# A change to a kernel

A Trainium2 kernel in raw Bass. Each change is traced through the code before it is run; then its result is given, and at the end why.

## The inputs

From the reference program:

~~~python
D_MODEL = 1024
BATCH = 1
SEQ = 256
DEPTH = 1
N_MOD = 6
EPS = 1e-6
GM_CHUNK = 128
GM_HEAD = 128
GM_GROUPS = D_MODEL // GM_HEAD
GM_WIDTH = GM_GROUPS * GM_HEAD
SSM_INNER = 2 * D_MODEL
SSM_HEAD_DIM = 64
SSM_HEADS = SSM_INNER // SSM_HEAD_DIM
SSM_GROUPS = 8
SSM_STATE = 128
SSM_CONV = 4
SSM_CHUNK = 128
CONV_DIM = SSM_INNER + 2 * SSM_GROUPS * SSM_STATE
D_FF = 4 * D_MODEL
IN_SIZES = (GM_WIDTH, GM_WIDTH, SSM_INNER, CONV_DIM, SSM_HEADS, D_MODEL, D_MODEL)
IN_WIDTH = sum(IN_SIZES)
DEPTH_2 = 2
N_MIXERS = 3
D_FF_2 = 2816
LN_EPS = 1e-5
DEEPNORM_ALPHA = (2 * DEPTH_2) ** 0.25
DEEPNORM_BETA = (8 * DEPTH_2) ** -0.25
A_HEADS = 8
A_HEAD_DIM = D_MODEL // A_HEADS
MOBA_BLOCK = 256
MOBA_TOPK = 3
MOBA_Q_CHUNK = 32
REL_BUCKETS = 32
REL_MAX_EXACT = REL_BUCKETS // 2
REL_MAX_DIST = 128
POOL_WINDOWS = (2, 4, 8, 16)
POOL_GROUP = D_MODEL // len(POOL_WINDOWS)
C_HEADS = 4
C_HEAD_DIM = D_MODEL // C_HEADS
C_CONV = 4
C_CHUNK = 64
_drawn_inputs = setup_inputs
def setup_inputs(seed=0):
    out = dict(first_inputs(seed))
    for name, value in second_inputs(seed + 1).items():
        if name != "x":
            out[name + "_2"] = value
    return out
def setup_inputs(seed=0):
    import zlib
    import numpy as np
    out = dict(_drawn_inputs(seed))
    spreads = {}
    factors = {'b_mod': 3.4,
     'gm_norm_w': 22.004,
     'gm_bs': 4.761,
     'conv_b': 8.0,
     'd_skip': 6.682,
     'ssm_norm_w': 6.571,
     'rel_bias_2': 4.799}
    for name, (base, spread) in spreads.items():
        noise = np.random.default_rng([zlib.crc32(name.encode()), seed]).standard_normal(out[name].shape)
        drawn = base * np.exp(spread * noise) if base else spread * noise
        out[name] = jnp.asarray(drawn.astype(out[name].dtype))
    for name, factor in factors.items():
        out[name] = (out[name] * factor).astype(out[name].dtype)
    return out
~~~

## The kernel

This version passes the check below. Parts that the changes do not touch are left out, as marked.

~~~python
import concourse.bass as bass
from concourse import mybir
from contextlib import ExitStack
F32 = mybir.dt.float32
F32R = mybir.dt.float32r
ACT = mybir.ActivationFunctionType
ALU = mybir.AluOpType
AX = mybir.AxisListType
P = 128
T = 256
TT = T // P
D = 1024
KD = D // P
CHUNK = 512
PANEL = 4 * CHUNK
BANKS = 4
# ... lines 17 to 21 left out
HEADS = 8
# ... lines 23 to 25 left out
HP = 64
# ... lines 27 to 29 left out
MASKED = -1e30
BIAS_COLS = 2 * T
STAGES = (
# ... lines 33 to 41 left out
INDEX = {s[0]: n for n, s in enumerate(STAGES)}
# ... lines 43 to 57 left out
FIRST_GROUP = [sum(s[2] for s in STAGES[:n]) for n in range(len(STAGES) + 1)]
PANELS = FIRST_PANEL[-1]
COLS, _at = {}, 0
for _name, _n in (("b_mod", 48), ("gm_norm", 8), ("conv_b", 32), ("conv_w", 32 * CONV), ("ssm_norm", 16),
                  ("final", 8), ("ln_g", 48), ("ln_b", 48), ("pool_scale", 8), ("d_skip", 16)):
    COLS[_name] = _at
    _at += _n
NCOLS = _at
def two_blocks(nc, panels, x_in, c_in, cols_in, heads_in, ws_in, bs_in, wdt_in, rel_in, onehot_in, inv_in,
               skew, out):
    ctx = ExitStack()
    with ctx:
        def sb(name, shape, dt=F32, stack=ctx):
            return stack.enter_context(nc.sbuf_tensor(name, shape, dt))
# ... lines 72 to 74 left out
        ev = sb("ev", [P, 2, BANKS, T])
        XS = sb("XS", [P, KD, 2, T])
        st = sb("st", [P, 4, T])
        part = sb("part", [P, 2, T])
        ident = sb("ident", [P, P])
        ident_r = sb("ident_r", [32, 32], F32R)
        ones = sb("ones", [P, P])
        mean_w = sb("mean_w", [P, P])
        gmean_w = sb("gmean_w", [P, P])
        cols = sb("cols", [P, NCOLS])
        tiny = sb("tiny", [P, 2])
# ... lines 86 to 89 left out
        v_t = sb("v_t", [P, KD, T], F32, phase)
# ... lines 91 to 110 left out
        z_t = sb("z_t", [P, 16, T], F32, phase)
        tri = sb("tri", [P, P], F32, phase)
# ... lines 113 to 118 left out
        cb = sb("cb", [P, 2, 3 * P], F32, phase)
        dtv = sb("dtv", [P, 5, TT, 32], F32, phase)
        ea = sb("ea", [P, 32], F32, phase)
        cum_r = sb("cum_r", [32, 2, T], F32R, phase)
# ... lines 123 to 147 left out
        pu = sb("pu", [P, KD, T], F32, pooling)
# ... lines 149 to 156 left out
        banks = ctx.enter_context(nc.psum_tensor("banks", [P, 2 * BANKS, CHUNK], F32))
# ... lines 158 to 161 left out
        corrected, summed, activated = sem("corrected"), sem("summed"), sem("activated")
        posted, operand_hi, operand_lo = sem("posted"), sem("operand_hi"), sem("operand_lo")
        bank_done, bank_corr, bank_sum, bank_x = (sem(f"bank_{n}") for n in ("done", "corrected", "summed", "x"))
        act_step = sem("act_step")
        vec_step = sem("vec_step")
        S = {n: sem(n) for n in (
            "x_loaded params_loaded c_loaded late_loaded consts_ready c_silu c_hi c_lo c_zero mod_cols mod_ready "
            "squares stat_sums stat_var stat_root stat_mean norm_part norm_centred norm_y norm_hi norm_lo norm_x ident_r_ready "
            "sgu_vn sgu_vt sgu_vcopy sgu_mix sgu_y sgu_hi sgu_lo ws_masked "
            "wdt_hi wdt_lo dt_raw dt_corr dt_y dt_exp dt_one dt_ln dt_ea dt_a cum_done cum_got cum_hi cum_lo "
            "cb_done cb_copied cb_masked xt_done xdt_done row_done seg_done exp_done m_done y_done y_skip "
            "y_gated y_sq y_sums y_var y_root y_f y_hi y_lo "
            "rel_loaded rel_masked rev_done rev_copied rev_stored near_loaded "
            "vt_done v_copied s_done s_biased s_max conv_first conv_tap tiny_set p_exp p_norm pt_done pt_copied o_done o_copied o_hi o_lo "
            "pool_hi pool_lo pool_f inv_loaded x_stored").split()}
        block = ctx.enter_context(nc.Block())
        xb = XS[:, :, 0, :]
        conv_w = cols[:, COLS["conv_w"]:COLS["conv_w"] + 32 * CONV].rearrange("p (g n) -> p g n", n=BANKS * CONV)
        conv_b = cols[:, COLS["conv_b"]:COLS["conv_b"] + 32].rearrange("p (g b) -> p g b", b=BANKS)
        sq = XS[:, :, 1, :]
        ev8 = ev[:, :, :, :].rearrange("p a b t -> p (a b) t")
        def decay(n):
            flat = ev[:, :, :, :].rearrange("p a b t -> p (a b t)")
            return flat[:, n % 2 * 6 * P:(n % 2 + 1) * 6 * P]
# ... lines 186 to 192 left out
        def by_group(t):
            return t.rearrange("p (g b) t -> p g b t", b=BANKS)
# ... lines 195 to 223 left out
        def run(eng, s, split, take_up):
            kb, n = STAGES[s][1:3]
            if kb == 8:
                def body(g, u, turn):
                    split(*ahead(s, g, u, turn, 0))
                    last = isinstance(g, int) and g == n - 1
                    if last:
                        take_up(s, g, (FIRST_GROUP[s] + u) % 2)
                    split(*ahead(s, g, u, turn, 1))
                    if not last:
                        take_up(s, g, (FIRST_GROUP[s] + u) % 2)
                groups(eng, s, body)
                return
            for q in range(FIRST_PANEL[s], FIRST_PANEL[s + 1]):
                a = q + SPLIT
                last = q == FIRST_PANEL[s + 1] - 1
                if a < PANELS and not last:
                    split(a, a % RAW, a % SPLIT, a // RAW)
                for g in range(n):
                    if through(s, g) == q + 1:
                        take_up(s, g, (FIRST_GROUP[s] + g) % 2)
                if a < PANELS and last:
                    split(a, a % RAW, a % SPLIT, a // RAW)
        @block.sync
        def _(sp):
            sp.dma_start(cols[:, :], cols_in).then_inc(S["params_loaded"], 16)
# ... lines 250 to 269 left out
        def _(pool):
            pool.memset(c_r[:, :, :].bitcast(F32), 0.0).then_inc(S["c_zero"], 1)
            pool.memset(ident[:, :], 0.0).then_inc(S["consts_ready"], 1)
            pool.memset(ones[:, :], 1.0).then_inc(S["consts_ready"], 1)
            pool.memset(mean_w[:, :], 1.0 / D).then_inc(S["consts_ready"], 1)
            pool.memset(gmean_w[:, :], 1.0 / T).then_inc(S["consts_ready"], 1)
            pool.memset(tri[:, :], 1.0).then_inc(S["consts_ready"], 1)
            pool.wait_ge(S["consts_ready"], 5)
            pool.affine_select(out=ident[:, :], in_=ident[:, :], compare_op=ALU.not_equal, fill=1.0,
                               base=0, pattern=[[-1, P]], channel_multiplier=1).then_inc(S["consts_ready"], 1)
            pool.affine_select(out=tri[:, :], in_=tri[:, :], compare_op=ALU.is_ge, fill=0.0,
                               base=0, pattern=[[1, P]], channel_multiplier=-1).then_inc(S["consts_ready"], 1)
# ... lines 282 to 286 left out
            pool.affine_select(out=ws[:, :, :], in_=ws[:, :, :], compare_op=ALU.is_ge, fill=0.0, base=0,
                               pattern=[[0, KD], [1, P]], channel_multiplier=-1).then_inc(S["ws_masked"], 1)
            pool.wait_ge(S["ws_masked"], 1)
            pool.memset(rel[32:33, :], MASKED).then_inc(S["rel_masked"], 1)
            pool.dma_start(rel[0:32, :], rel_in).then_inc(S["rel_loaded"], 16)
            pool.dma_start(onehot[:, :], onehot_in).then_inc(S["rel_loaded"], 16)
            pool.wait_ge(S["rev_copied"], HEADS)
# ... lines 294 to 300 stand in the diff
                    both = cb[:, g % 2, :].rearrange("p (a i) -> p a i", i=P)[:, 0:3:2, :]
# ... lines 302 to 318 stand in the diff
                        .then_inc(S["y_lo"], 1)
            pool.wait_ge(panel_used, FIRST_PANEL[INDEX["out"]])
            row = HEADS * BIAS_COLS - 1
            skewed = skew.rearrange("q n -> (q n)")[P - 1:P - 1 + P * row].rearrange("(q n) -> q n", n=row)
            for h in range(HEADS):
                pool.dma_start(near[:, h, :], skewed[:, h * BIAS_COLS:h * BIAS_COLS + T]).then_inc(S["near_loaded"], 16)
            def add_first_group(n):
                k = n - 2
                pool.wait_ge(posted, before("posted", INDEX[NORMED[k]]) + 1)
# ... lines 328 to 336 left out
            pool.wait_ge(panel_used, FIRST_PANEL[INDEX["ff1"]])
            pool.dma_start(inv[:, :, :], inv_in).then_inc(S["inv_loaded"], 16)
            add_first_group(3)
            for i in range(6):
# ... lines 341 to 346 left out
                for m in range(KD if i < 5 else 0):
                    pool.wait_ge(S["norm_lo"], KD * (3 + i) + m + 1)
                    at = COLS["ln_b"] + KD * i + m
# ... lines 350 to 352 left out
        def _(pe):
            def products(group_u, panel_slot, operand, k, starts, stops, chunks=range(4), ready=None, each=None):
# ... lines 355 to 357 left out
                for b, c in order:
                    acc = banks[:, BANKS * group_u + b, :]
                    at = c * CHUNK + b * P
# ... lines 361 to 396 left out
            def operand_of(name, blocks):
                return lambda k: pe.wait_ge(operand_lo, before("operand", INDEX[name]) + -(-k // blocks))
# ... lines 399 to 430 left out
            def stats(n, mean, stage=None):
                b = stat_bank(stage)
                to = banks[:, b, :] if mean else banks[:, b, T:2 * T]
                first = BANKS - 1 if stage in NORMED else 0
                for m in range(first, KD):
                    if stage in NORMED and m == first:
                        pe.wait_ge(S["norm_part"], 3 * NORMED.index(stage) + 3)
                        both = part[:, :, :]
                    else:
                        pe.wait_ge(S["squares"], KD * n + m + 1)
                        both = XS[:, m, :, :]
# ... lines 442 to 450 left out
            pe.wait_ge(S["consts_ready"], 7)
# ... lines 452 to 461 left out
            pe.wait_ge(summed, 4)
# ... lines 463 to 465 left out
            for name in ("v", "gate_a", "gate_b"):
                stage_k8(name, H)
# ... lines 468 to 475 stand in the diff
                if m % 2:
                    last.then_inc(S["sgu_vt"], 1)
            pe.wait_ge(S["ws_masked"], 1)
            for m in range(KD):
                if m % 2 == 0:
                    pe.wait_ge(S["sgu_vcopy"], m // 2 + 1)
                for t in range(TT):
                    to = banks[:, (5, 6, 7, 0)[m // 2], (m % 2 * TT + t) * P:(m % 2 * TT + t + 1) * P]
                    pe.matmul(to, v_nat[:, m, t, :], ws[:, m, :], start=True, stop=False)
                    last = pe.matmul(to, ones[0:1, :], bs[0:1, m * P:m * P + P], start=False, stop=True)
                if m % 2:
                    last.then_inc(S["sgu_mix"], 1)
# ... lines 488 to 497 stand in the diff
                    last = pe.matmul(acc[:, 0:32], H[:, k, 1, t * P:t * P + P], wdt_r[:, k, 0, :],
                                     start=False, stop=k == KD - 1)
# ... lines 500 to 511 stand in the diff
            rest = INDEX["mod_rest"]
            def rest_columns(g):
                pe.wait_ge(summed, FIRST_GROUP[rest] + g + 1)
                mod_columns(mod_tail, banks[:, 1, 3 * P + 4 * g:3 * P + 4 * g + 4], 4)
            def scores_and_tokens(g):
                if g:
                    pe.wait_ge(S["cb_copied"], g)
                pe.matmul(banks[:, 1, 0:T], B[:, g, 0:P], C[:, g, :], start=True, stop=True)
                pe.matmul(banks[:, 1, T:3 * P], B[:, g, P:T], C[:, g, P:T], start=True, stop=True)\
                    .then_inc(S["cb_done"], 1)
                if g:
                    pe.wait_ge(S["xdt_done"], 2 * g)
                for t in range(TT):
                    for m in range(2):
                        last = pe.transpose(banks[:, 2, (2 * t + m) * P:(2 * t + m + 1) * P],
                                            xbc[:, 2 * g + m, t * P:t * P + P], ident[:, :])
# ... lines 528 to 534 stand in the diff
                    pe.matmul(banks[:, 3 + n % 2, r * T:r * T + T], pick, cum_r[:, 0, :], start=True, stop=False)
                    last = pe.matmul(banks[:, 3 + n % 2, r * T:r * T + T], pick, cum_r[:, 1, :], start=False, stop=True)
                last.then_inc(S["row_done"], 1)
            def head_outputs(n):
                g = n // 2
                pe.wait_ge(S["m_done"], n + 1)
                pe.wait_ge(S["xdt_done"], 2 * (g + 1))
                if n >= 2:
                    pe.wait_ge(S["y_skip"], n - 1)
                m_of = decay(n)
                for r in range(2):
                    to = banks[HP * r:HP * r + HP, 5 + n % 2, 0:T]
# ... lines 547 to 550 left out
                last.then_inc(S["y_done"], 1)
            def group_sums(g):
                pe.wait_ge(S["y_sq"], 2 * (g + 1))
                if g:
                    pe.wait_ge(S["y_var"], g)
                for m in range(2):
                    last = pe.matmul(banks[:, 7, 0:T], gmean_w[:, :], sq[:, 2 * (g % 2) + m, :],
                                     start=m == 0, stop=m == 1)
# ... lines 559 to 564 stand in the diff
                if n < pairs and n % 2 == 0:
                    scores_and_tokens(n // 2)
                if n < pairs:
                    decay_rows(n)
                    if n % 2 and n > 1:
                        pe.wait_ge(S["cb_copied"], n // 2 + 1)
# ... lines 571 to 576 left out
            pe.wait_ge(S["cb_copied"], SSM_GROUPS)
# ... lines 578 to 593 left out
            pe.wait_ge(summed, FIRST_GROUP[INDEX["att_out"]])
# ... lines 595 to 600 left out
            def att_scores(h):
                if h >= 2:
                    pe.wait_ge(S["s_max"], h - 1)
                to = banks[:, 4 + h % 2, :]
# ... lines 605 to 634 left out
            feed_forward(2)
            stage_k8("pool_in", H, norm_block(norm[0] - 2))
# ... lines 637 to 645 stand in the diff
                    acc = banks[:, BANKS * ((FIRST_GROUP[s] + m // 4) % 2) + m % 4, :]
                    pe.matmul(acc, w_hi[:, FIRST_PANEL[s] % SPLIT, at:at + P], pair, start=k == 0, stop=False)
                    last = pe.matmul(acc[:, 0:T], w_lo[:, FIRST_PANEL[s] % SPLIT, at:at + P], pair[:, 0:T],
# ... lines 649 to 655 left out
        def _(act):
            def split(q, r, sl, turn):
                act.wait_ge(loaded[r], 16 * turn + 16)
                need(act, panel_used, q - SPLIT + 1)
                for half in range(2):
                    w = slice(half * PANEL // 2, (half + 1) * PANEL // 2)
                    act.activation(w_hi[:, sl, w], raw[:, r, w], ACT.Copy).then_inc(panel_hi, 1)
# ... lines 663 to 693 left out
            def stage(name, post):
                def take_up(s, g, G):
                    if STAGES[s][3] != "mod":
                        correction(s, g, G)
                    post(s, g, G)
                run(act, INDEX[name], split, take_up)
            def nothing(s, g, G):
                pass
            def activate_into(func, dest):
                def post(s, g, G):
                    act.wait_ge(summed, FIRST_GROUP[s] + g + 1)
                    act.activation(by_group(dest[:, :, :])[:, g, :, :], ev[:, G, :, :], func).then_inc(activated, 1)
                return post
# ... lines 707 to 711 left out
            def conv_first_tap(s, g, G):
                act.wait_ge(summed, FIRST_GROUP[s] + g + 1)
# ... lines 714 to 717 left out
            def conv_silu(s, g, G):
                act.wait_ge(posted, before("posted", s) + g + 1)
                act.activation(by_group(xbc[:, :, :])[:, g, :, :], ev[:, G, :, :], ACT.Silu).then_inc(activated, 1)
            def round_into(dest, blocks=BANKS):
                view = dest[:, :, 0, :].rearrange("p (g b) t -> p g b t", b=blocks)
                def post(s, g, G):
                    act.wait_ge(posted, before("posted", s) + g + 1)
                    act.activation(view[:, g, :, :], ev[:, G, 0:blocks, :], ACT.Copy).then_inc(operand_hi, 1)
                return post
            def glu_post(s, g, G):
                act.wait_ge(summed, FIRST_GROUP[s] + g + 1)
                act.activation(ev[:, G, 0:2, :], ev[:, G, 0:2, :], ACT.Silu).then_inc(activated, 1)
# ... lines 730 to 739 left out
            def root(n):
                load_table(ACT.Sqrt)
                act.wait_ge(S["stat_var"], n + 1)
                act.activation(st[:, 1, :], st[:, 1, :], ACT.Sqrt).then_inc(S["stat_root"], 1)
# ... lines 744 to 752 left out
            act.activation(c_s[:, :], c_f[:, :], ACT.Silu).then_inc(S["c_silu"], 1)
            act.wait_ge(S["c_silu"], 1)
            act.wait_ge(S["c_zero"], 1)
            act.activation(c_r[:, :, 0], c_s[:, :], ACT.Copy).then_inc(S["c_hi"], 1)
            split(0, 0, 0, 0)
            split(1, 1, 1, 0)
            def start_work(s, g, G):
                if g == 0:
                    act.wait_ge(S["x_loaded"], 16)
                    for half in range(2):
                        act.activation(by_group(sq)[:, half, :, :], by_group(xb)[:, half, :, :], ACT.Square)\
                            .then_inc(S["squares"], BANKS)
                    return
                for h in range(*((0, 2), (2, 5), (5, 8))[g - 1]):
                    act.wait_ge(S["rev_done"], h + 1)
                    act.activation(rev[:, h, :], banks[:, 1 + h % 2, :], ACT.Copy).then_inc(S["rev_copied"], 1)
            stage("mod_norm", start_work)
            act.wait_ge(S["consts_ready"], 7)
            act.activation(ident_r[:, :], ident[0:32, 0:32], ACT.Copy).then_inc(S["ident_r_ready"], 1)
            root(0)
            norm_rounded(0, ev8, mod[:, 0:8])
            stage("u", activate_into(ACT.Gelu_apprx_tanh, u_t))
            stage("v", v_post)
            act.wait_ge(S["rev_stored"], 16)
            stage("gate_a", activate_into(ACT.Sigmoid, gate_a))
            stage("gate_b", activate_into(ACT.Sigmoid, gate_b))
            root(1)
            for j in range(4):
                act.wait_ge(S["sgu_vt"], j + 1)
                act.activation(v_nat[:, 2 * j:2 * j + 2, :, :].rearrange("p m t d -> p (m t d)"),
                               banks[:, 1 + j, :], ACT.Copy).then_inc(S["sgu_vcopy"], 1)
# ... lines 784 to 800 left out
            conv_body(1, 1, None)
            with act.Fori(1, n // 2) as turn:
# ... lines 803 to 821 stand in the diff
                    g = n // 2
                    act.wait_ge(S["cb_done"], g + 1)
                    if g >= 2:
# ... lines 825 to 832 stand in the diff
                    m = n - 2
                    act.wait_ge(S["y_gated"], m + 1)
# ... lines 835 to 846 stand in the diff
            stage("branch_ssm", round_into(MX))
            stage("out", squares_post)
# ... lines 849 to 855 left out
            def layer_norm(last=False):
                root(norms[0] + 1)
                if not last:
                    at = COLS["ln_b"] + KD * (norms[0] - 3)
# ... lines 860 to 873 left out
            for h in range(HEADS + 4):
# ... lines 875 to 880 left out
                if 2 <= h < HEADS + 2:
# ... lines 882 to 885 left out
                    act.activation(probs_t[:, m % 2, :], banks[:, 6, 0:3 * P], ACT.Copy).then_inc(S["pt_copied"], 1)
                if h >= 4:
                    m = h - 4
                    act.wait_ge(S["o_copied"], m + 1)
                    act.activation(H[:, m, 0, :], o_t[:, m % 2, :], ACT.Copy).then_inc(S["o_hi"], 1)
            stage("att_out", squares_post)
            layer_norm()
# ... lines 893 to 901 stand in the diff
            layer_norm()
            feed_forward(3, last=True)
        @block.vector
        def _(vec):
            steps = [0]
            def step(ins):
                steps[0] += 1
                ins.then_inc(vec_step, 1)
                vec.wait_ge(vec_step, steps[0])
# ... lines 911 to 913 left out
            def split(q, r, sl, turn):
                for half in range(2):
                    w = slice(half * PANEL // 2, (half + 1) * PANEL // 2)
                    vec.wait_ge(panel_hi, 2 * q + half + 1)
                    vec.tensor_tensor(w_lo[:, sl, w], raw[:, r, w], w_hi[:, sl, w], ALU.subtract).then_inc(panel_lo, 1)
            def take_sum(s, g, G, dest=None):
                vec.wait_ge(corrected, before("corrected", s) + g + 1)
                to = ev[:, G, :, :] if dest is None else dest
                vec.tensor_tensor(to, banks[:, BANKS * G:BANKS * G + BANKS, 0:T], ev[:, G, :, :], ALU.add)\
                    .then_inc(summed, 1)
            def own_sum(s, g):
                vec.wait_ge(summed, FIRST_GROUP[s] + g + 1)
            def bank_post(s, g, G, b, new_x):
# ... lines 927 to 932 left out
                vec.tensor_tensor(e, banks[:, BANKS * G + b, 0:T], e, ALU.add).then_inc(summed if last else bank_sum, 1)
# ... lines 934 to 938 left out
            def stage(name, post, dest=None):
                def take_up(s, g, G):
                    if STAGES[s][3] == "mod":
                        vec.wait_ge(panel_used, through(s, g))
                        vec.tensor_copy(dest[0:2, g, :], banks[0:2, BANKS * G, :]).then_inc(summed, 1)
                        return
                    take_sum(s, g, G, None if dest is None else by_group(dest[:, :, :])[:, g, :, :])
                    post(s, g, G)
                run(vec, INDEX[name], split, take_up)
            def nothing(s, g, G):
# ... lines 949 to 987 left out
            def gate_post(s, g, G):
                own_sum(s, g)
                a = by_group(gate_a[:, :, :])[:, g, :, :]
                vec.tensor_tensor(a, a, ev[:, G, :, :], ALU.mult).then_inc(posted, 1)
            def mix_post(s, g, G):
# ... lines 993 to 995 left out
                vec.tensor_tensor(e, e, by_group(gate_a[:, :, :])[:, g, :, :], ALU.add).then_inc(posted, 1)
                lo_into(MX[:, :, :, :])(s, g, G)
            def scale_post(s, g, G):
                own_sum(s, g)
                for b in range(BANKS):
                    at = COLS["pool_scale"] + BANKS * g + b
# ... lines 1002 to 1004 left out
            def variance(n, mean, eps, stage=None):
                vec.wait_ge(S["stat_sums"], n + 1)
                b = stat_bank(stage)
                if mean:
                    vec.tensor_copy(st[:, 0, :], banks[:, b, 0:T]).then_inc(S["stat_mean"], 1)
                    vec.wait_ge(S["stat_mean"], n - 3)
                    step(vec.tensor_tensor(st[:, 3, :], st[:, 0, :], st[:, 0, :], ALU.mult))
                    step(vec.tensor_tensor(st[:, 1, :], banks[:, b, T:2 * T], st[:, 3, :], ALU.subtract))
                    vec.tensor_scalar(st[:, 1, :], st[:, 1, :], 0.0, eps, ALU.max, ALU.add).then_inc(S["stat_var"], 1)
                else:
                    vec.tensor_scalar(st[:, 1, :], banks[:, b, T:2 * T], eps, None, ALU.add).then_inc(S["stat_var"], 1)
# ... lines 1016 to 1023 stand in the diff
                        vec.wait_ge(S["norm_centred"], KD * (k - 3) + m + 1)
                    vec.scalar_tensor_tensor(dest[:, m, :], xb[:, m, :], scale[:, m:m + 1], st[:, 2, :], ALU.mult,
                                             ALU.mult).then_inc(S["norm_y"], 1)
                def lo(m):
                    vec.wait_ge(S["norm_hi"], KD * k + m + 1)
                    if bias is None:
                        ins = vec.tensor_tensor(H[:, m, 1, :], dest[:, m, :], H[:, m, 0, :], ALU.subtract)
                    else:
                        ins = vec.scalar_tensor_tensor(H[:, m, 1, :], dest[:, m, :], bias[:, m:m + 1], H[:, m, 0, :],
# ... lines 1033 to 1052 left out
            vec.tensor_tensor(c_r[:, :, 1], c_s[:, :], c_r[:, :, 0], ALU.subtract).then_inc(S["c_lo"], 1)
# ... lines 1054 to 1061 left out
            stage("u", nothing)
            stage("v", nothing)
            stage("gate_a", nothing)
# ... lines 1065 to 1078 stand in the diff
                    vec.wait_ge(S["sgu_mix"], j + 1)
                    mixed = banks[:, (5, 6, 7, 0)[j], :].rearrange("p (m t) -> p m t", m=2)
                    vec.tensor_tensor(ev8[:, two, :], mixed, u_t[:, two, :], ALU.mult).then_inc(S["sgu_y"], 1)
                if j:
                    two = slice(2 * j - 2, 2 * j)
# ... lines 1084 to 1088 left out
            def conv_post(s, g, G):
                own_sum(s, g)
                vec.wait_ge(S["conv_first"], g + 1)
                for tap in range(1, CONV):
                    if tap > 1:
                        vec.wait_ge(S["conv_tap"], (CONV - 2) * g + tap - 1)
                    for b in range(BANKS):
                        w = conv_w[:, g, CONV * b + tap:CONV * b + tap + 1]
                        last = vec.scalar_tensor_tensor(ev[:, G, b, :], pad[:, b, tap:tap + T], w, ev[:, G, b, :],
                                                        ALU.mult, ALU.add)
                    last.then_inc(S["conv_tap"] if tap < CONV - 1 else posted, 1)
            def conv_take_up(s, g, G):
                vec.wait_ge(posted, before("posted", s) + g)
# ... lines 1102 to 1113 stand in the diff
            vec.wait_ge(S["dt_exp"], 1)
            vec.tensor_scalar(scratch, scratch, 1.0, None, ALU.add).then_inc(S["dt_one"], 1)
            vec.wait_ge(S["dt_ln"], 1)
            step(vec.scalar_tensor_tensor(dt_v, y_v, 0.0, scratch, ALU.max, ALU.add))
            vec.wait_ge(S["dt_ea"], 1)
# ... lines 1119 to 1128 stand in the diff
            rest = INDEX["mod_rest"]
            for n in range(pairs + 5):
                if n < pairs and n % 2 == 0:
                    g = n // 2
                    vec.wait_ge(S["xt_done"], g + 1)
                    if g >= 2:
                        vec.wait_ge(S["y_done"], 2 * (g - 1))
                    for t in range(TT):
                        vec.tensor_tensor(xdt(g, t).rearrange("p (h d) -> p h d", h=4),
# ... lines 1138 to 1153 stand in the diff
                    vec.wait_ge(S["y_done"], m + 1)
                    vec.scalar_tensor_tensor(xbc[:, m, :], xbc[:, m, :], cols[:, at:at + 1],
                                             banks[:, 5 + m % 2, 0:T], ALU.mult, ALU.add).then_inc(S["y_skip"], 1)
                if n >= 4 and n % 2 == 0 and n < pairs + 4:
# ... lines 1158 to 1166 stand in the diff
                        vec.scalar_tensor_tensor(xbc[:, m, :], xbc[:, m, :], cols[:, at:at + 1], st[:, 2 + g % 2, :],
                                                 ALU.mult, ALU.mult).then_inc(S["y_f"], 1)
                if n < pairs and n % 2:
# ... lines 1170 to 1173 left out
                    vec.tensor_copy(mod_tail, banks[0:2, 0, :]).then_inc(summed, 1)
# ... lines 1175 to 1189 left out
            def layer_norm(stage_name, i, last=False):
                k = norms[0]
                at = KD * i
# ... lines 1193 to 1204 left out
            for h in range(HEADS + 5):
                if h < HEADS:
# ... lines 1207 to 1219 left out
                    vec.tensor_scalar(sm[:, h, 2:4], sm[:, h, 0:2], -1.0, None, ALU.mult).then_inc(S["s_max"], 1)
# ... lines 1221 to 1234 left out
                if h >= 5:
                    m = h - 5
                    vec.wait_ge(S["o_hi"], m + 1)
                    vec.tensor_tensor(H[:, m, 1, :], o_t[:, m % 2, :], H[:, m, 0, :], ALU.subtract)\
                        .then_inc(S["o_lo"], 1)
            stage_x("att_out", deep_x, norms[0] - 3)
# ... lines 1241 to 1248 stand in the diff
                    mark(vec.tensor_copy(pw[:, w, b, 0:reach], src[:, b, 0:reach]))
                    step(vec.tensor_tensor(pw[:, w, b, reach:T], src[:, b, reach:T], src[:, b, 0:T - reach], ALU.add))
                    src, reach = pw[:, w, :, :], 2 * reach
                vec.wait_ge(S["inv_loaded"], 16)
                edge = max(WINDOWS)
                both = (2 * g, 2 * g + 1)
                for w in both:
                    b = slice(2 * w, 2 * w + 2)
                    mark(vec.tensor_tensor(pooled[:, b, 0:edge], pw[:, w, b, 0:edge],
                                           inv[:, w, :].unsqueeze(1).to_broadcast([P, 2, edge]), ALU.mult))
                    step(vec.scalar_tensor_tensor(pooled[:, b, edge:T], pw[:, w, b, edge:T], 1.0 / WINDOWS[w],
                                                  pu[:, b, edge:T], ALU.mult, ALU.subtract))
# ... lines 1261 to 1270 stand in the diff
            stage_x("pool_out", deep_x, norms[0] - 3)
            layer_norm("pool_out", 4)
            feed_forward(3, 5, last=True)
def kernel(**inputs):
    import numpy as np
# ... lines 1276 to 1278 left out
    def chunks(w):
        k, n = w.shape
        return w.reshape(k // P, P, n // CHUNK, CHUNK).transpose(2, 0, 1, 3).reshape(-1, P, CHUNK)
    def glu_chunks(w):
        k, n = w.shape
        return chunks(w.reshape(k, 2, n // 2 // T, T).transpose(0, 2, 1, 3).reshape(k, n))
    w_in, w_mod = f["w_in"][0], f["w_mod"][0]
    u, v, z, xbc, dt, ga, gb = np.split(w_in, np.cumsum([D, D, 2 * D, 4 * D, SSM_HEADS, D])[:], axis=1)
    gu, down = f["ffn_w_gu_2"], f["ffn_w_down_2"]
    a_in, b_in = f["a_w_in_2"][0], f["b_w_in_2"][0]
    grouped = f["b_w_group_2"][0].reshape(4, 2, P, T).transpose(0, 2, 1, 3).reshape(4, P, CHUNK)
    stream = np.concatenate([
        chunks(w_mod[:, :2 * D]), chunks(u), chunks(v), chunks(ga), chunks(gb), chunks(f["w_branch_gm"][0]),
        chunks(xbc), chunks(z), chunks(w_mod[:, 2 * D:]), chunks(f["w_branch_ssm"][0]), chunks(f["w_out"][0]),
# ... lines 1293 to 1299 stand in the diff
    conv_w = f["conv_w"][0].reshape(CONV, 32, P).transpose(2, 1, 0).reshape(P, 32 * CONV)
    cols = np.concatenate([
# ... lines 1302 to 1304 left out
        columns(np.repeat(f["d_skip"][0], HP))], axis=1)
# ... lines 1306 to 1311 left out
    tokens = np.arange(1, 17, dtype=np.float32)
# ... lines 1313 to 1334 left out
~~~

## The check

Each version is built for the chip and then run in the instruction-level simulator with its race detector on. The run must end, and the outputs must be finite and agree with the reference within bounds. A version can fail by a data race, a semaphore race, a deadlock, NaN or inf, wrong values, a read of memory that it has not written, or a refusal by the build. The simulator fills memory that was never written with NaN and refuses most reads of bytes that still belong to an earlier tile. The race detector takes semaphore waits and drains, with what follows from them, as order. Queue order serves between TensorE's matmuls and transposes, except in the row-tile case below; on another engine it does not order a compute instruction's write after an earlier compute instruction's read, whatever the distance. It also counts as data races, when nothing orders them, two engines on one PSUM bank and 32-partition quadrant, reads included; two matmuls from different row tiles of one tiling mode into one bank and quadrant; and two Pool instructions in which different Q7 cores both read or both write the same 16 partitions, the cores being counted from each operand's start partition. A wait on an engine's compute instruction covers its earlier compute instructions. Most reads of SBUF or PSUM bytes last written under another tensor's name are refused, padding included.

## Change 1, to the kernel above

~~~diff
--- before.py
+++ after.py
@@ -294,7 +294,7 @@
             pool.dma_start(skew.rearrange("q (h t) -> q h t", t=BIAS_COLS), rev[:, :, :]).then_inc(S["rev_stored"], 16)
             pool.wait_ge(S["rev_stored"], 16)
             pairs = 2 * SSM_GROUPS
-            for n in range(pairs + 5):
+            for n in range(pairs + 6):
                 if n < pairs and n % 2 == 0:
                     g = n // 2
                     pool.wait_ge(S["cb_copied"], g + 1)
@@ -302,17 +302,18 @@
                     pool.affine_select(out=both, in_=both, compare_op=ALU.is_ge, fill=0.0, base=0,
                                        pattern=[[0, 2], [1, P]], channel_multiplier=-1).then_inc(S["cb_masked"], 1)
                 if n < pairs:
-                    pool.wait_ge(S["exp_done"], n + 1)
+                    pool.wait_ge(S["exp_done"], 4 * (n + 1))
                     pool.wait_ge(S["cb_masked"], n // 2 + 1)
                     two = decay(n).rearrange("p (r i) -> p r i", r=2)
-                    pool.tensor_tensor(two, two, cb[:, n // 2 % 2, :].unsqueeze(1).to_broadcast([P, 2, 3 * P]),
-                                       ALU.mult).then_inc(S["m_done"], 1)
+                    pool.scalar_tensor_tensor(two, two, 1.0, cb[:, n // 2 % 2, :].unsqueeze(1)
+                                              .to_broadcast([P, 2, 3 * P]), ALU.min, ALU.mult)\
+                        .then_inc(S["m_done"], 1)
                 if 2 <= n < pairs + 2:
                     m = n - 2
                     pool.wait_ge(S["y_skip"], m + 1)
                     pool.tensor_tensor(xbc[:, m, :], xbc[:, m, :], z_t[:, m, :], ALU.mult).then_inc(S["y_gated"], 1)
-                if n >= 6 and n % 2 == 0:
-                    g = (n - 6) // 2
+                if n >= 8 and n % 4 in (0, 1):
+                    g = (n - 7) // 2
                     two = slice(2 * g, 2 * g + 2)
                     pool.wait_ge(S["y_hi"], g + 1)
                     pool.tensor_tensor(YB[:, two, 1, :], xbc[:, two, :], YB[:, two, 0, :], ALU.subtract)\
@@ -468,8 +469,7 @@
             pe.wait_ge(summed, FIRST_GROUP[INDEX["branch_gm"]])
             stats(1, False)
             for m in range(KD):
-                if m % 4 == 0:
-                    pe.wait_ge(S["sgu_vn"], m // 4 + 1)
+                pe.wait_ge(S["sgu_vn"], m + 1)
                 for t in range(TT):
                     last = pe.transpose(banks[:, 1 + m // 2, (m % 2 * TT + t) * P:(m % 2 * TT + t + 1) * P],
                                         v_t[:, m, t * P:t * P + P], ident[:, :])
@@ -488,10 +488,10 @@
             stage_k8("branch_gm", YA, lambda k: pe.wait_ge(S["sgu_lo"], 4))
             stage_k8("xbc", H)
             stage_k8("z", H)
-            pe.wait_ge(summed, FIRST_GROUP[INDEX["mod_rest"]])
+            pe.wait_ge(summed, FIRST_GROUP[INDEX["mod_rest"]] - 1)
             pe.wait_ge(S["wdt_lo"], 1)
             for t in range(TT):
-                acc = banks[:, 4, t * 64:t * 64 + 64]
+                acc = banks[:, 0, t * 64:t * 64 + 64]
                 for k in range(KD):
                     pe.matmul(acc, H[:, k, 0, t * P:t * P + P], wdt_r[:, k, :, :].rearrange("p a h -> p (a h)"),
                               start=k == 0, stop=False)
@@ -500,12 +500,12 @@
             last.then_inc(S["dt_raw"], 1)
             a_v = dtv[:, 3, :, :]
             pe.wait_ge(S["dt_a"], 1)
-            pe.matmul(banks[:, 5, 0:32], tri[:, :], a_v[:, 0, :], start=True, stop=True)
-            pe.matmul(banks[:, 5, 32:64], ones[:, :], a_v[:, 0, :], start=True, stop=False)
-            pe.matmul(banks[:, 5, 32:64], tri[:, :], a_v[:, 1, :], start=False, stop=True)
-            pe.matmul(banks[0:32, 6, 0:P], a_v[:, 0, :], tri[:, :], start=True, stop=True)
-            pe.matmul(banks[0:32, 6, P:T], a_v[:, 0, :], ones[:, :], start=True, stop=False)
-            pe.matmul(banks[0:32, 6, P:T], a_v[:, 1, :], tri[:, :], start=False, stop=True)\
+            pe.matmul(banks[:, 1, 0:32], tri[:, :], a_v[:, 0, :], start=True, stop=True)
+            pe.matmul(banks[:, 1, 32:64], ones[:, :], a_v[:, 0, :], start=True, stop=False)
+            pe.matmul(banks[:, 1, 32:64], tri[:, :], a_v[:, 1, :], start=False, stop=True)
+            pe.matmul(banks[0:32, 2, 0:P], a_v[:, 0, :], tri[:, :], start=True, stop=True)
+            pe.matmul(banks[0:32, 2, P:T], a_v[:, 0, :], ones[:, :], start=True, stop=False)
+            pe.matmul(banks[0:32, 2, P:T], a_v[:, 1, :], tri[:, :], start=False, stop=True)\
                 .then_inc(S["cum_done"], 1)
             B = xbc[:, 16:24, :]
             C = xbc[:, 24:32, :]
@@ -528,7 +528,7 @@
                 last.then_inc(S["xt_done"], 1)
             def decay_rows(n):
                 if n >= 2:
-                    pe.wait_ge(S["seg_done"], 4 * (n - 1))
+                    pe.wait_ge(S["exp_done"], 4 * (n - 1))
                 for r in range(2):
                     h = 2 * n + r
                     pick = ident_r[:, h:h + 1].to_broadcast([32, P])
@@ -559,6 +559,7 @@
                 last.then_inc(S["y_sums"], 1)
             pe.wait_ge(S["cum_lo"], 1)
             pe.wait_ge(S["cum_got"], 1)
+            pe.wait_ge(summed, FIRST_GROUP[INDEX["mod_rest"]])
             pe.wait_ge(S["ident_r_ready"], 1)
             pairs = 2 * SSM_GROUPS
             for n in range(pairs + 3):
@@ -637,9 +638,9 @@
             s = INDEX["pool_group"]
             pe.wait_ge(panel_lo, 2 * (FIRST_PANEL[s] + 1))
             pe.wait_ge(summed, FIRST_GROUP[s])
-            for m in range(KD):
+            for m in (4, 5, 6, 7, 0, 1, 2, 3):
                 if m % 4 == 0:
-                    pe.wait_ge(S["pool_lo"], m // 4 + 1)
+                    pe.wait_ge(S["pool_lo"], 1 if m else 2)
                 for k in range(2):
                     at = (m // 2) * CHUNK + k * T + (m % 2) * P
                     pair = PG[:, m // 2 * 2 + k, :, :].rearrange("p a t -> p (a t)")
@@ -803,19 +804,20 @@
                 conv_body(2 * turn, 0, turn)
                 conv_body(2 * turn + 1, 1, turn)
             conv_silu(s, n - 1, (G + 1) % 2)
-            stage("z", activate_into(ACT.Silu, z_t))
             act.wait_ge(S["late_loaded"], 64)
             act.activation(wdt_r[:, :, 0, :], wdt[:, :, :], ACT.Copy).then_inc(S["wdt_hi"], 1)
+            stage("z", activate_into(ACT.Silu, z_t))
             act.activation(ea[:, :], heads[:, 1, :], ACT.Exp).then_inc(S["dt_ea"], 1)
             act.wait_ge(S["dt_raw"], 1)
-            act.activation(dtv[:, 0, :, :], banks[:, 4, 0:P].rearrange("p (t a h) -> p t a h", t=TT, a=2)[:, :, 1, :],
+            act.activation(dtv[:, 0, :, :], banks[:, 0, 0:P].rearrange("p (t a h) -> p t a h", t=TT, a=2)[:, :, 1, :],
                            ACT.Copy).then_inc(S["dt_corr"], 1)
             act.wait_ge(S["dt_y"], 1)
             act.activation(dtv[:, 0, :, :], dtv[:, 0, :, :], ACT.Exp).then_inc(S["dt_exp"], 1)
             act.wait_ge(S["dt_one"], 1)
             act.activation(dtv[:, 0, :, :], dtv[:, 0, :, :], ACT.Ln).then_inc(S["dt_ln"], 1)
             act.wait_ge(S["cum_done"], 1)
-            act.activation(cum_r[:, 0, :], banks[0:32, 6, 0:T], ACT.Copy).then_inc(S["cum_hi"], 1)
+            act.activation(cum_r[:, 0, :], banks[0:32, 2, 0:T], ACT.Copy).then_inc(S["cum_hi"], 1)
+            act.wait_ge(S["cum_got"], 1)
             pairs = 2 * SSM_GROUPS
             for n in range(pairs + 5):
                 if n < pairs and n % 2 == 0:
@@ -825,8 +827,15 @@
                         act.wait_ge(S["m_done"], 2 * (g - 1))
                     act.activation(cb[:, g % 2, :], banks[:, 1, 0:3 * P], ACT.Copy).then_inc(S["cb_copied"], 1)
                 if n < pairs:
-                    act.wait_ge(S["seg_done"], 4 * (n + 1))
-                    act.activation(decay(n), decay(n), ACT.Exp).then_inc(S["exp_done"], 1)
+                    act.wait_ge(S["row_done"], n + 1)
+                    if n >= 2:
+                        act.wait_ge(S["y_done"], n - 1)
+                    for r in range(2):
+                        h = 2 * n + r
+                        for t, (at, size) in enumerate(((0, T), (T, P))):
+                            act.activation(decay(n)[:, 3 * P * r + at:3 * P * r + at + size],
+                                           banks[:, 3 + n % 2, r * T + t * P:r * T + T], ACT.Exp,
+                                           bias=dtv[:, 4, t, h:h + 1]).then_inc(S["exp_done"], 1)
                     q = FIRST_PANEL[INDEX["mod_rest"]] + n + SPLIT
                     split(q, q % RAW, q % SPLIT, q // RAW)
                 if 2 <= n < pairs + 2:
@@ -835,12 +844,12 @@
                     if m >= 4:
                         act.wait_ge(S["y_sums"], m // 2 - 1)
                     act.activation(sq[:, m % 4, :], xbc[:, m, :], ACT.Square).then_inc(S["y_sq"], 1)
-                if n >= 4 and n % 2 == 0 and n < pairs + 4:
-                    g = (n - 4) // 2
-                    act.wait_ge(S["y_var"], g + 1)
-                    act.activation(st[:, g % 2, :], st[:, g % 2, :], ACT.Sqrt).then_inc(S["y_root"], 1)
-                if 5 <= n < pairs + 5 and n % 2 == 1:
-                    g = (n - 5) // 2
+                if n >= 6 and n % 4 == 2:
+                    j = (n - 6) // 4
+                    act.wait_ge(S["y_var"], 2 * j + 2)
+                    act.activation(st[:, 0:2, :], st[:, 0:2, :], ACT.Sqrt).then_inc(S["y_root"], 1)
+                if n >= 7 and n % 4 in (3, 0):
+                    g = (n - 6) // 2
                     act.wait_ge(S["y_f"], 2 * (g + 1))
                     act.activation(YB[:, 2 * g:2 * g + 2, 0, :], xbc[:, 2 * g:2 * g + 2, :], ACT.Copy)\
                         .then_inc(S["y_hi"], 1)
@@ -893,9 +902,9 @@
             feed_forward(1)
             feed_forward(2)
             stage("pool_in", nothing)
-            for g in range(2):
+            for n, g in enumerate((1, 0)):
                 b = slice(BANKS * g, BANKS * g + BANKS)
-                act.wait_ge(S["pool_f"], g + 1)
+                act.wait_ge(S["pool_f"], n + 1)
                 act.activation(PG[:, b, 0, :], pooled[:, b, :], ACT.Copy).then_inc(S["pool_hi"], 1)
             stage("pool_group", round_into(H))
             stage("pool_out", squares_post)
@@ -1016,8 +1025,6 @@
             def inverse_root(n):
                 vec.wait_ge(S["stat_root"], n + 1)
                 step(vec.reciprocal(st[:, 2, :], st[:, 1, :]))
-            def over_blocks(row):
-                return row.unsqueeze(1).to_broadcast([P, BANKS, T])
             def apply_norm(k, dest, scale, bias, mean, operand=True):
                 def scaled(m):
                     if mean:
@@ -1065,14 +1072,10 @@
             stage("gate_b", nothing)
             variance(1, False, EPS)
             inverse_root(1)
-            for g in range(2):
-                v4 = by_group(v_t[:, :, :])[:, g, :, :]
-                step(vec.tensor_tensor(v4, v4, over_blocks(st[:, 2, :]), ALU.mult))
-                for b in range(BANKS):
-                    m = BANKS * g + b
-                    at = COLS["gm_norm"] + m
-                    last = vec.tensor_scalar(v_t[:, m, :], v_t[:, m, :], cols[:, at:at + 1], None, ALU.mult)
-                last.then_inc(S["sgu_vn"], 1)
+            for m in range(KD):
+                at = COLS["gm_norm"] + m
+                vec.scalar_tensor_tensor(v_t[:, m, :], v_t[:, m, :], cols[:, at:at + 1], st[:, 2, :], ALU.mult,
+                                         ALU.mult).then_inc(S["sgu_vn"], 1)
             for j in range(5):
                 if j < 4:
                     two = slice(2 * j, 2 * j + 2)
@@ -1102,12 +1105,12 @@
                 take_sum(s, g, G, pad[:, :, CONV - 1:CONV - 1 + T])
                 conv_post(s, g, G)
             run(vec, INDEX["xbc"], split, conv_take_up)
-            stage("z", nothing)
             vec.wait_ge(S["wdt_hi"], 1)
             vec.tensor_tensor(wdt_r[:, :, 1, :], wdt[:, :, :], wdt_r[:, :, 0, :], ALU.subtract).then_inc(S["wdt_lo"], 1)
+            stage("z", nothing)
             scratch, y_v, dt_v, a_v, ncum = (dtv[:, n, :, :] for n in range(5))
             vec.wait_ge(S["dt_corr"], 1)
-            step(vec.tensor_tensor(y_v, banks[:, 4, 0:P].rearrange("p (t a h) -> p t a h", t=TT, a=2)[:, :, 0, :],
+            step(vec.tensor_tensor(y_v, banks[:, 0, 0:P].rearrange("p (t a h) -> p t a h", t=TT, a=2)[:, :, 0, :],
                                    scratch, ALU.add))
             step(vec.tensor_tensor(y_v, y_v, heads[:, 0, :].unsqueeze(1).to_broadcast([P, TT, 32]), ALU.add))
             vec.scalar_tensor_tensor(scratch, y_v, -1.0, y_v, ALU.mult, ALU.min).then_inc(S["dt_y"], 1)
@@ -1119,10 +1122,10 @@
             vec.scalar_tensor_tensor(a_v, dt_v, -1.0, ea[:, :].unsqueeze(1).to_broadcast([P, TT, 32]),
                                      ALU.mult, ALU.mult).then_inc(S["dt_a"], 1)
             vec.wait_ge(S["cum_done"], 1)
-            vec.tensor_scalar(ncum, banks[:, 5, 0:64].rearrange("p (t h) -> p t h", t=TT), -1.0, None, ALU.mult)\
+            vec.tensor_scalar(ncum, banks[:, 1, 0:64].rearrange("p (t h) -> p t h", t=TT), -1.0, None, ALU.mult)\
                 .then_inc(S["cum_got"], 1)
             vec.wait_ge(S["cum_hi"], 1)
-            vec.tensor_tensor(cum_r[:, 1, :], banks[0:32, 6, 0:T], cum_r[:, 0, :], ALU.subtract)\
+            vec.tensor_tensor(cum_r[:, 1, :], banks[0:32, 2, 0:T], cum_r[:, 0, :], ALU.subtract)\
                 .then_inc(S["cum_lo"], 1)
             vec.wait_ge(S["cum_got"], 1)
             pairs = 2 * SSM_GROUPS
@@ -1138,16 +1141,6 @@
                                           banks[:, 2, t * T:t * T + T].rearrange("p (h d) -> p h d", h=4),
                                           dtv[:, 2, t, 4 * g:4 * g + 4].unsqueeze(2).to_broadcast([P, 4, HP]),
                                           ALU.mult).then_inc(S["xdt_done"], 1)
-                if n < pairs:
-                    vec.wait_ge(S["row_done"], n + 1)
-                    if n >= 2:
-                        vec.wait_ge(S["y_done"], n - 1)
-                    for r in range(2):
-                        h = 2 * n + r
-                        for t, (at, size) in enumerate(((0, T), (T, P))):
-                            vec.tensor_scalar(decay(n)[:, 3 * P * r + at:3 * P * r + at + size],
-                                              banks[:, 3 + n % 2, r * T + t * P:r * T + T],
-                                              ncum[:, t, h:h + 1], 0.0, ALU.add, ALU.min).then_inc(S["seg_done"], 1)
                 if 2 <= n <= pairs + 1:
                     m = n - 2
                     at = COLS["d_skip"] + m
@@ -1158,9 +1151,9 @@
                     g = (n - 4) // 2
                     vec.wait_ge(S["y_sums"], g + 1)
                     vec.tensor_scalar(st[:, g % 2, :], banks[:, 7, 0:T], EPS, None, ALU.add).then_inc(S["y_var"], 1)
-                if 5 <= n < pairs + 5 and n % 2 == 1:
-                    g = (n - 5) // 2
-                    vec.wait_ge(S["y_root"], g + 1)
+                if n >= 7 and n % 4 in (3, 0):
+                    g = (n - 6) // 2
+                    vec.wait_ge(S["y_root"], g // 2 + 1)
                     step(vec.reciprocal(st[:, 2 + g % 2, :], st[:, g % 2, :]))
                     for m in (2 * g, 2 * g + 1):
                         at = COLS["ssm_norm"] + m
@@ -1241,8 +1234,10 @@
             layer_norm("att_out", 1)
             feed_forward(1, 2)
             feed_forward(2, 3)
-            def pool_post(s, g, G):
-                own_sum(s, g)
+            def pool_take_up(s, n, G):
+                g = 1 - n
+                take_sum(s, n, G, by_group(pu[:, :, :])[:, g, :, :])
+                own_sum(s, n)
                 src, reach = pu, 1
                 for w in range(2 * g + 2):
                     b = slice(max(2 * w, BANKS * g), BANKS * g + BANKS)
@@ -1261,10 +1256,10 @@
                 b = slice(BANKS * g, BANKS * g + BANKS)
                 vec.tensor_tensor(pooled[:, b, 0:edge], pooled[:, b, 0:edge], pu[:, b, 0:edge], ALU.subtract)\
                     .then_inc(S["pool_f"], 1)
-            stage("pool_in", pool_post, pu)
-            for g in range(2):
+            run(vec, INDEX["pool_in"], split, pool_take_up)
+            for n, g in enumerate((1, 0)):
                 b = slice(BANKS * g, BANKS * g + BANKS)
-                vec.wait_ge(S["pool_hi"], g + 1)
+                vec.wait_ge(S["pool_hi"], n + 1)
                 vec.tensor_tensor(PG[:, b, 1, :], pooled[:, b, :], PG[:, b, 0, :], ALU.subtract)\
                     .then_inc(S["pool_lo"], 1)
             stage("pool_group", scale_post)
@@ -1293,7 +1288,7 @@
         chunks(f["w_ff1"][0]), chunks(f["w_ff2"][0]),
         glu_chunks(gu[0, 0]), chunks(down[0, 0]), chunks(a_in), chunks(f["a_w_out_2"][0]),
         glu_chunks(gu[0, 1]), chunks(down[0, 1]), glu_chunks(gu[1, 0]), chunks(down[1, 0]),
-        chunks(b_in), grouped, chunks(f["b_w_out_2"][0]), glu_chunks(gu[1, 1]), chunks(down[1, 1])])
+        chunks(np.concatenate([b_in[:, CHUNK:], b_in[:, :CHUNK]], axis=1)), grouped, chunks(f["b_w_out_2"][0]), glu_chunks(gu[1, 1]), chunks(down[1, 1])])
     panels = stream.reshape(PANELS, 4, P, CHUNK).transpose(0, 2, 1, 3).reshape(PANELS, P, PANEL)
     def columns(a):
         return a.reshape(-1, P).T
~~~

### Trace

1. The diff, in order.
 - Pool: loop to `pairs + 6`, `exp_done` wait times 4, `tensor_tensor` becomes `scalar_tensor_tensor` (min 1.0, mult), `y_lo` at n≥8.
 - PE, SGU: per-block `sgu_vn` wait.
 - PE, dt: banks 4, 5, 6 become 0, 1, 2; the `summed` wait drops by 1 and the full wait is added before the pair loop.
 - PE: `decay_rows` waits `exp_done`. The pool_group order becomes 4..7, 0..3.
 - ACT: `wdt_hi` before z; new banks; `cum_got` wait; four Exp per pair straight from banks 3/4 with bias `dtv[:, 4]`; paired Sqrt; `y_hi` moved; pool order 1, 0.
 - Vector: fused `v_t` scaling, `wdt_lo` before z, new banks, seg block removed, reciprocal moved, `pool_take_up`.
 - Host: `b_in` halves swapped.

2. Banks of dt. Is the last z group in banks 4-7? Group counts before mod_rest, from the stream widths over 512: 4, 2, 2, 2, 2, 2, 8, 4 = 26. The last z group is number 25, odd, so banks 4-7. `summed` ≥ 25 covers groups 0..24, so banks 0-3 are free. ACT reads bank 0, then `dt_corr`, then Vector reads bank 0; PE waits `dt_a` before going on. After `cum_done`, ACT reads bank 2 and Vector bank 1. Vector reads bank 2 only after `cum_hi`. PE waits `cum_lo` and `cum_got` before scores go to bank 1, and the restored `summed` wait covers bank 4. No collision.

3. `wdt_hi` early. ACT needs only `late_loaded` 64, and Vector takes `wdt_hi` after xbc, needing nothing from z. No printed cycle exists. The DMAs that raise `late_loaded` are in left-out lines.

4. Exp into `decay(n)`. Shapes: bank slices r*T..r*T+256 and r*T+128..r*T+256 go to 256 and 128 columns, 384 per r, 768 in all. The bias is a [P,1] operand that Vector wrote before `cum_got`, which ACT waits on. Can ACT write `decay(1)`, elements 768..1535 of ev, over its own earlier read of `ev[:, 1]` in the z Silu? ACT's `dt_corr` follows that Silu, Vector waits on it, and ACT waits `dt_y`, so the read is covered. For n≥2, `y_done` n-1 covers PE's read of pair n-2, and PE had waited on Pool's `m_done`.

5. Rows. `decay_rows(2)` waits `exp_done` 4, the four reads of pair 0; `decay_rows(9)` waits 32, pair 7; `decay_rows(15)` waits 56, pair 13. Pool at n waits 4(n+1), at n=15 64, the total. With the Vector block gone, nothing printed waits on `seg_done`. Banks 3 and 4 now have one reader, ACT.

6. Values. The old clamp came before Exp. Now the masked triangle of a diagonal block has a positive exponent, which may be large. If Exp overflows to +inf, Pool takes min(inf, 1.0) = 1 and then multiplies by the masked cb, 0, giving 0. On the kept side the value is at most about 1 and is unchanged. Thus no NaN comes from inf times 0. The intermediate in ev may be infinite. Whether the inputs reach exponents past 88 depends, among others, on `a_log` and the dt bias, whose draws are not printed. It stays a risk if the simulator objects to an inf that is later clamped.

7. The Pool operands are all SBUF (ev and cb), fp32, so the rule against PSUM on that engine holds. The Trainium skill does not say whether this two-operator form runs there; it stays a smaller risk.

8. Norm schedule. Vector `y_var` at n=4, 6, ..., 18 for g=0..7. ACT Sqrt at n=6, 10, 14, 18 waits 2, 4, 6, 8. Vector reciprocal at n=7, 8, 11, 12, 15, 16, 19, 20 gives g=(n-6)//2 = 0..7 and waits `y_root` 1, 1, 2, 2, ... ACT `y_hi` uses the same n within range 21. Pool `y_lo` at 8, 9, 12, 13, 16, 17, 20, 21 gives (n-7)//2 = 0..7 within range 22. All eight groups are met.

9. Does the delay overwrite st rows? At n=8 Vector writes `st[:, 0]` for g=2; g=0 was read at n=7 under `step`. In the same trip g=1 reads row 1, which is untouched until n=10. Sqrt at n=10 waits `y_var` 4, after both reads. Row 2 is rewritten at n=11, after `y_root` 2. ACT issued that Sqrt after waiting `y_f` 4 at n=8, so the old readers of rows 2 and 3 are finished.

10. Deadlock? ACT n=6 waits `y_var` 2. Vector gives it at n=6 from `y_sums` 2, which needs `y_sq` 4, done by ACT at n=5. ACT n=10 needs `y_sq` 8, done at n=9. ACT n=7 waits `y_f` 2 from Vector n=7, which needs only `y_root` 1 and `y_done` 6. Pool n=9 waits `y_hi` 2 from ACT n=8, which needs `y_gated` 7, given by Pool at n=8. The exact trip of `head_outputs` is left out, but ACT's `y_done` n-1 is what Vector already needed at the same n. No cycle appears.

11. SGU. The fused op reads `st[:, 2]`, written under `step`, and each block increments `sgu_vn` once, 8 in all. PE waits m+1. The product is the same up to rounding.

12. Pooling. The swapped `b_in` puts old columns 512..1023 in group 0, and `g = 1 - n` stores them in pu blocks 4..7. For g=1 the windows w=0..3 use blocks 4..7, then g=0 uses 0..3. These are disjoint parts. `pool_f`, `pool_hi` and `pool_lo` all count n in order 1, 0. PE waits 1 for m=4 and 2 for m=0. `grouped` and `pool_scale` remain indexed by m, so values agree.

13. Could ACT or Vector take pool_group's group 0 too early, now that PE does blocks 4..7 first? Both groups lie in one panel, and `run` takes them up at `through(s, g) == q + 1`. The line that increments after the m loop is left out; with an increment on the final matmul both groups are complete. Nothing printed places it earlier.

14. Weighing. No fault is established by the printed code. The riskiest new access is ACT's Exp from banks 3/4 into ev. It is closed by `act.wait_ge(S["row_done"], n + 1)`, `y_done` n-1 and the `exp_done` wait in `decay_rows`. The remaining doubts are an infinite intermediate before the clamp, then the new Pool form. A pass is forecast.

Verdict before the run: it passes the check (chance of passing: 66 in 100).

### Result

The version was refused by the build.

~~~text
ValueError: I-149: Engine Pool is invalid for TensorScalarPtr instruction. Must be DVE. A scalar_tensor_tensor runs only on the Vector engine (DVE), and the compiler refuses the program. Use nc.vector.scalar_tensor_tensor
  line 1327, in kernel: two_blocks(nc, *args)
  line 269, in two_blocks: @block.gpsimd
  line 308, in _: pool.scalar_tensor_tensor(two, two, 1.0, cb[:, n // 2 % 2, :].unsqueeze(1)
~~~

## Trying a fix

Step 7 left the two-operator Pool form as a risk; the build refuses it: `pool.scalar_tensor_tensor`, line 308, runs only on the Vector engine. One repair is a legal engine for the fused `ALU.min` and `ALU.mult`. Vector takes the fused instruction with its `exp_done` and `cb_masked` waits, keeping the clamp after Exp.

~~~diff
--- before.py
+++ after.py
@@ -302,11 +302,4 @@
                     pool.affine_select(out=both, in_=both, compare_op=ALU.is_ge, fill=0.0, base=0,
                                        pattern=[[0, 2], [1, P]], channel_multiplier=-1).then_inc(S["cb_masked"], 1)
-                if n < pairs:
-                    pool.wait_ge(S["exp_done"], 4 * (n + 1))
-                    pool.wait_ge(S["cb_masked"], n // 2 + 1)
-                    two = decay(n).rearrange("p (r i) -> p r i", r=2)
-                    pool.scalar_tensor_tensor(two, two, 1.0, cb[:, n // 2 % 2, :].unsqueeze(1)
-                                              .to_broadcast([P, 2, 3 * P]), ALU.min, ALU.mult)\
-                        .then_inc(S["m_done"], 1)
                 if 2 <= n < pairs + 2:
                     m = n - 2
@@ -1142,4 +1135,11 @@
                                           dtv[:, 2, t, 4 * g:4 * g + 4].unsqueeze(2).to_broadcast([P, 4, HP]),
                                           ALU.mult).then_inc(S["xdt_done"], 1)
+                if n < pairs:
+                    vec.wait_ge(S["exp_done"], 4 * (n + 1))
+                    vec.wait_ge(S["cb_masked"], n // 2 + 1)
+                    m_of = decay(n).rearrange("p (r i) -> p r i", r=2)
+                    vec.scalar_tensor_tensor(m_of, m_of, 1.0, cb[:, n // 2 % 2, :].unsqueeze(1)
+                                             .to_broadcast([P, 2, 3 * P]), ALU.min, ALU.mult)\
+                        .then_inc(S["m_done"], 1)
                 if 2 <= n <= pairs + 1:
                     m = n - 2
~~~

The form is already used on Vector with a broadcast operand, so the refusal should go. `m_done` still rises once per pair, 16 in all, and its waits still cover the reads of `cb` and writes of `ev`. Vector now waits in trip n for ACT's Exp of pair n, whose printed needs come from earlier Vector trips, so no cycle shows. An infinite Exp result and left-out waits remain the risks; a pass is likelier than not. Chance of passing: 77 in 100.

The patched version produced NaN or inf.

~~~text
NonfiniteError: dt.float32@banks_set+2048:[[4096, 128], [1, 256]]_acted has 31 nonfinite elements, 0.0946044921875%
~~~

### A second try, on top of the first

The first cause was right: the build refusal is gone, and a fault it hid, the risk in step 6, now shows. Offset 2048 is bank 4 at 512 floats a bank, and `[1, 256]` is the slice with `r` and `t` 0: an odd pair's first Exp. The activation gives 31 nonfinite values among 128 * 256. Bank plus `dtv[:, 4]` is a later sum minus an earlier one only on the kept side; in the masked triangle it is positive and overflows, and the check objects before `ALU.min` can act. The change removed the clamp at 0 before Exp. One repair is to clamp first, without returning that work to Vector. ACT can do so: Relu with scale -1 and positive sums gives minus the clamped exponent, and Exp with scale -1 follows after a wait.

~~~diff
--- before.py
+++ after.py
@@ -828,6 +828,8 @@
                         for t, (at, size) in enumerate(((0, T), (T, P))):
                             act.activation(decay(n)[:, 3 * P * r + at:3 * P * r + at + size],
-                                           banks[:, 3 + n % 2, r * T + t * P:r * T + T], ACT.Exp,
-                                           bias=dtv[:, 4, t, h:h + 1]).then_inc(S["exp_done"], 1)
+                                           banks[:, 3 + n % 2, r * T + t * P:r * T + T], ACT.Relu,
+                                           bias=dtv[:, 4, t, h:h + 1], scale=-1.0).then_inc(S["seg_done"], 1)
+                    act.wait_ge(S["seg_done"], 4 * (n + 1))
+                    act.activation(decay(n), decay(n), ACT.Exp, scale=-1.0).then_inc(S["exp_done"], 4)
                     q = FIRST_PANEL[INDEX["mod_rest"]] + n + SPLIT
                     split(q, q % RAW, q % SPLIT, q // RAW)
@@ -1116,5 +1118,5 @@
                                      ALU.mult, ALU.mult).then_inc(S["dt_a"], 1)
             vec.wait_ge(S["cum_done"], 1)
-            vec.tensor_scalar(ncum, banks[:, 1, 0:64].rearrange("p (t h) -> p t h", t=TT), -1.0, None, ALU.mult)\
+            vec.tensor_scalar(ncum, banks[:, 1, 0:64].rearrange("p (t h) -> p t h", t=TT), 1.0, None, ALU.mult)\
                 .then_inc(S["cum_got"], 1)
             vec.wait_ge(S["cum_hi"], 1)
~~~

Exp now sees only values at or below 0, so it cannot overflow. `seg_done` rises four per pair and orders the in-place Exp behind the Relus; one increment of 4 keeps the `exp_done` thresholds of PE and Vector. The sign flip is safe if, as is likely, no left-out line reads `ncum`. A fault later in the run, hidden until now, is the main risk; a pass is still likelier. Chance of passing: 76 in 100.

The patched version passed the check.

The run confirms both repairs together: the build accepts the form on Vector, and no nonfinite value or later fault remains. It was not run on a chip. The patch cures both faults. It gives up Pool's part of the masked multiply, and Exp no longer reads the banks directly, since Relu does. `ALU.min` with 1.0 is now redundant. That no left-out line reads `ncum` was a guess, and no run tested that hunk alone.

## Why change 1 failed

The deciding rule comes from the build: a `scalar_tensor_tensor` is accepted only on the Vector engine, wherever its operands lie. Before the change Pool issued a plain `tensor_tensor`, a form it accepts, because Vector had already clamped the exponent.

The second rule comes from the nonfinite check: it examines an activation's result as it is produced, so a clamp after Exp is too late. Vector's `ALU.add, ALU.min` against 0.0 had kept every exponent at or below 0.

On a chip. The build refuses this version, so no program exists and nothing reaches a chip.

The trace in hindsight. Step 7 went wrong. It checked that the Pool operands are SBUF and fp32, then left the instruction form as "a smaller risk". The memory and dtype of the operands settle nothing about the form, and step 14 ranked that doubt below the infinity and forecast a pass.

The printed code gave a warning, though not the rule. Every other printed `scalar_tensor_tensor` is issued by `vec`; the printed Pool compute calls are `memset`, `affine_select` and `tensor_tensor`. The edited call was the only printed one to put this form on that engine, and a build refusal comes before anything the simulator could find. That made it the first doubt to settle.

Step 6 named the second fault, an infinite intermediate before the clamp, but left it as a risk that hung on inputs whose draws are not printed. The first try's run reached it. The patched version clamps before Exp, so the question no longer depends on the draws. The counts in steps 2, 5, 8, 9 and 10 recount correctly.

To carry over. When a change turns a Pool `tensor_tensor` into `scalar_tensor_tensor` to fold in a clamp, check that the engine accepts the instruction form before checking operands or waits: the build accepts this one only on the Vector engine. Then check that a clamp moved behind Exp does not let Exp overflow first.
